# A change to a kernel

A Trainium2 kernel in raw Bass. Each change is traced through the code before it is run; then its result is given, and at the end why.

## The inputs

From the reference program:

~~~python
D_MODEL = 1024
BATCH = 1
SEQ = 256
DEPTH = 1
DEC_BATCH = 8
DEC_SEQ = 8
PAST_LEN = 2048
PAGE_SIZE = 128
MIX_WIDTH = D_MODEL
MOBA_HEADS = 8
MOBA_HEAD_DIM = 64
D_MOBA = MOBA_HEADS * MOBA_HEAD_DIM
MOBA_BLOCK = 256
MOBA_TOPK = 3
Q_BLOCK = 32
ROPE_THETA = 500000.0
ROPE_DIMS = MOBA_HEAD_DIM // 4
GLA_HEADS = 4
GLA_DK = 64
GLA_DV = 128
D_GLA_K = GLA_HEADS * GLA_DK
D_GLA = GLA_HEADS * GLA_DV
GLA_GATE_RANK = 16
GLA_GATE_NORM = 16.0
GLA_CHUNK = 64
D_FF = 2816
N_SUBLAYERS = 3
ALPHA = (2.0 * DEPTH) ** 0.25
BETA = (8.0 * DEPTH) ** -0.25
LN_EPS = 1e-5
RMS_EPS = 1e-6
MIX_COLS = (D_MOBA, D_MOBA, D_MOBA, D_GLA_K, D_GLA_K, D_GLA, D_GLA, GLA_GATE_RANK)
MIX_SPLITS = tuple(int(s) for s in np.cumsum(MIX_COLS)[:-1])
D_MIX_IN = int(sum(MIX_COLS))
kernel_name = 'hybrid_moba_gla_macaron_step'
_drawn_inputs = setup_inputs
def setup_inputs(seed: int = 0) -> dict:
    key = jax.random.key(seed)
    ks = jax.random.split(key, 21)
    n_pages = PAST_LEN // PAGE_SIZE
    n_phys = (DEC_BATCH * n_pages * 5) // 4
    def nrm(k, shape, scale):
        return jax.random.normal(k, shape, jnp.float32) * scale
    page_table = jax.random.permutation(ks[5], n_phys)[:DEC_BATCH * n_pages]
    page_table = page_table.reshape(DEC_BATCH, n_pages).astype(jnp.int32)
    return {
        'x_prompt': nrm(ks[0], (BATCH, SEQ, D_MODEL), 1.0),
        'x_sample': nrm(ks[1], (DEC_BATCH, DEC_SEQ, D_MODEL), 1.0),
        'cache_k': nrm(ks[2], (DEPTH, n_phys, PAGE_SIZE, MOBA_HEADS, MOBA_HEAD_DIM), 1.0),
        'cache_v': nrm(ks[3], (DEPTH, n_phys, PAGE_SIZE, MOBA_HEADS, MOBA_HEAD_DIM), 1.0),
        'state_gla': nrm(ks[4], (DEPTH, DEC_BATCH, GLA_HEADS, GLA_DK, GLA_DV), 1.0),
        'page_table': page_table,
        'c_prompt': nrm(ks[6], (BATCH, D_MODEL), 1.0),
        'c_sample': nrm(ks[7], (DEC_BATCH, D_MODEL), 1.0),
        'w_ada': nrm(ks[8], (DEPTH, D_MODEL, 3 * N_SUBLAYERS * D_MODEL), 0.5 * D_MODEL ** -0.5),
        'b_ada': nrm(ks[9], (DEPTH, 3 * N_SUBLAYERS * D_MODEL), 0.01),
        'ln_g': 1.0 + nrm(ks[10], (DEPTH, N_SUBLAYERS, D_MODEL), 0.01),
        'ln_b': nrm(ks[11], (DEPTH, N_SUBLAYERS, D_MODEL), 0.01),
        'w_ffn1_in': nrm(ks[12], (DEPTH, D_MODEL, 2 * D_FF), D_MODEL ** -0.5),
        'w_ffn1_out': nrm(ks[13], (DEPTH, D_FF, D_MODEL), BETA * D_FF ** -0.5),
        'w_mix_in': nrm(ks[14], (DEPTH, D_MODEL, D_MIX_IN), D_MODEL ** -0.5),
        'w_gk_up': nrm(ks[15], (DEPTH, GLA_GATE_RANK, D_GLA_K), GLA_GATE_RANK ** -0.5),
        'b_gk': nrm(ks[16], (DEPTH, D_GLA_K), 0.1),
        'gla_norm_g': 1.0 + nrm(ks[17], (DEPTH, GLA_DV), 0.01),
        'w_mix_out': nrm(ks[18], (DEPTH, MIX_WIDTH, D_MODEL), BETA * MIX_WIDTH ** -0.5),
        'w_ffn2_in': nrm(ks[19], (DEPTH, D_MODEL, 2 * D_FF), D_MODEL ** -0.5),
        'w_ffn2_out': nrm(ks[20], (DEPTH, D_FF, D_MODEL), BETA * D_FF ** -0.5),
    }
def setup_inputs(seed=0):
    import zlib
    import numpy as np
    out = dict(_drawn_inputs(seed))
    spreads = {}
    factors = {'ln_g': 3.106, 'gla_norm_g': 200.0, 'cache_v': 15.89, 'ln_b': 5.512, 'cache_k': 4.979}
    for name, (base, spread) in spreads.items():
        noise = np.random.default_rng([zlib.crc32(name.encode()), seed]).standard_normal(out[name].shape)
        drawn = base * np.exp(spread * noise) if base else spread * noise
        out[name] = __import__('jax').numpy.asarray(drawn.astype(out[name].dtype))
    for name, factor in factors.items():
        out[name] = (out[name] * factor).astype(out[name].dtype)
    return out
~~~

## The kernel

This version passes the check below. Parts that the changes do not touch are left out, as marked.

~~~python
from contextlib import ExitStack
import numpy as np
import concourse.bass as bass
from concourse import mybir
F32 = mybir.dt.float32
F32R = mybir.dt.float32r
I32 = mybir.dt.int32
ALU = mybir.AluOpType
ACT = mybir.ActivationFunctionType
X_AXIS = mybir.AxisListType.X
P = 128
D = 1024
KT = D // P
S = 256
NB, T = 8, 8
NS = NB * T
N = S + NS
TILES = [(0, P), (P, P), (S, NS)]
FF = 2816
FC = FF // P
H, HD = 8, 64
HP = H // 2
# ... lines 23 to 32 left out
NM = 9
NC = 1 + NB
ALPHA = 2.0 ** 0.25
LN_EPS, RMS_EPS = 1e-5, 1e-6
NEG = -1e30
STORED_MIX = 6
WORK = 9088
NPAIR = NB // 2
RING = 16
GROUPS = RING // 4
QR = H * T
CQ, CK, CV, CQG, CKG, CVG, CGG = 0, 4, 8, 12, 14, 16, 20
NCH = 24
SLOT = 2048
# ... lines 47 to 52 stand in the diff
        return 32
    return 32 * sum(1 for m in range(n % R, n + 1, R) if not MO <= m < MO + 2)
def is_ada(n):
    return n < F1 or (F1 <= n < O1 and (n - F1) % 2 == 1) or A2 <= n < MI
ADA_AT = {n: m for m, n in enumerate([n for n in range(END) if is_ada(n)])}
PAIR_AT = [0, 2, 1, 3] + list(range(4, 18))
WSLOTS = [n for n in range(END) if not is_ada(n)]
WPOS = {n: i for i, n in enumerate(WSLOTS)}
PARTS = [0 if is_ada(n) else 1 for n in range(END)]
def wbuf(n):
    return WPOS[n] % 2
def before_refill(n):
    return WSLOTS[WPOS[n] - 2] + 1 if WPOS[n] >= 2 else 0
def rounded(s, k):
# ... lines 67 to 69 left out
def mix_fills(k):
    fills = []
    if 3 <= k <= 6:
        fills += [("po", k - 3)]
# ... lines 74 to 94 left out
PAGE_GROUPS = [("k", 0, j, bi) for j in range(4) for bi in range(2)]
# ... lines 96 to 112 left out
for _i in range(NPAIR):
    _m = 4 * _i + 3
    FILLS += point_fills(_m) + point_fills(_m + 1)
    if _i:
        PAGE_GROUPS += [("v", _i - 1, g, 1) for g in range(4)]
        FILLS += [("pick", _i - 1)]
    FILLS += [("p", _i, q) for q in range(5)]
    for _j in range(4):
        if _i + 1 < NPAIR:
            PAGE_GROUPS += [("k", _i + 1, _j, bi) for bi in range(2)]
            FILLS += ([("own", _i + 1)] if _j == 3 else []) + key_fills(_i + 1, _j)
            FILLS += point_fills(_m + 2 + _j) if _j < 2 else []
        PAGE_GROUPS += [("v", _i, _j, 0)]
PAGE_GROUPS += [("v", NPAIR - 1, g, 1) for g in range(4)]
FILLS += [("pick", NPAIR - 1)]
GROUP_AT = {key: n for n, key in enumerate(PAGE_GROUPS)}
# ... lines 129 to 132 left out
def place_groups():
    queue, last, buf, before = [(MI + x) % R for x in range(R)] + [IN_H], {}, [], []
    for n in range(len(PAGE_GROUPS)):
# ... lines 136 to 165 left out
def shape_constants():
    p = np.arange(P)
    parts = {}
    parts["ident"] = np.eye(P)
    parts["comb"] = (np.arange(NC)[None] == p[:, None] % 32).astype(float)
    parts["mean"] = np.full((P, P), 1.0 / D)
    parts["gmean"] = np.full((P, P), 1.0 / GV)
    parts["eps"] = np.full((P, 1), LN_EPS)
# ... lines 174 to 180 left out
    parts["rot"] = rot
# ... lines 182 to 189 left out
    parts["cos"], parts["sin"] = cos, sin
# ... lines 191 to 193 left out
    parts["causal"] = np.concatenate([c1, c2], 1)
    c_, bi_, hh_, t_ = p // 32, p // 16 % 2, p // 8 % 2, p % 8
    own = np.full((P, NPAIR, NS), NEG)
    for r in range(P):
        for i in range(NPAIR):
            b = 2 * i + bi_[r]
            own[r, i, b * T:b * T + t_[r] + 1] = 0.0
    parts["own"] = own.reshape(P, -1)
    f = np.arange(4 * HD)[None]
    parts["diag"] = ((f // P == bi_[:, None]) & (f // HD % 2 == hh_[:, None])).astype(float)
    f = np.arange(HP * 2 * T)[None]
    parts["sel"] = ((f // 16 == c_[:, None]) & (f // 8 % 2 == bi_[:, None]) & (f % 8 == t_[:, None])).astype(float)
    tie = (np.arange(NBLK)[None, :] < np.arange(NBLK)[:, None]).astype(float)
    parts["tie"] = np.broadcast_to(tie.reshape(1, -1), (P, NBLK * NBLK))
    reset = np.ones((P, N))
    reset[:, [0] + [S + T * b for b in range(NB)]] = 0.0
    parts["reset"] = reset
# ... lines 211 to 214 left out
    parts["gmask"] = np.stack(masks, 1).reshape(P, -1).astype(float)
    parts["bmask"] = (np.arange(NB)[None] == q // T).astype(float)
    at, out = {}, []
    w = 0
    for name, a in parts.items():
# ... lines 220 to 223 left out
CAT, CTAB = shape_constants()
# ... lines 225 to 232 left out
def layer_kernel(nc, a, o):
    ctx = ExitStack()
    with ctx:
# ... lines 236 to 240 left out
        def C(name, rows=P):
            lo, hi = CAT[name]
            return cst[0:rows, lo:hi]
        with ExitStack() as weights:
            raw = sb("raw", [P, R, SLOT], F32, weights)
            wh = sb("wh", [P, 2, SLOT], F32R, weights)
            wl = sb("wl", [P, 2, SLOT], F32R, weights)
        ring = sb("ring", [P, RING, 512])
        kT = sb("kT", [P, 2, HP, 512])
        prob = sb("prob", [P, PAST])
        PT = sb("PT", [P, NPAGE, P])
        X = sb("X", [P, KT, N])
        Z = sb("Z", [P, KT, N])
# ... lines 254 to 256 left out
        Hh = sb("Hh", [P, KT, N], F32R)
        Hl = sb("Hl", [P, KT, N], F32R)
# ... lines 259 to 273 left out
        Qz = sb("Qz", [P, NB, HP, 32])
        knew = sb("knew", [P, HP, NS])
        vnew = sb("vnew", [P, H * HD])
        with ExitStack() as ffn:
            Gh = sb("Gh", [P, FC, N], F32R, ffn)
            Gl = sb("Gl", [P, FC, N], F32R, ffn)
        with ExitStack() as ends:
            sq = sb("sq", [P, 2, 2, N], F32, ends)
            xn = sb("xn", [P, 3, D], F32, ends)
            crow = sb("crow", [NC, D], F32, ends)
            csig = sb("csig", [NC, D], F32, ends)
            prow = sb("prow", [NPRM, P], F32, ends)
            scaled = sb("scaled", [P, KT, N], F32, ends)
        with ExitStack() as mixer:
            M = sb("M", [P, NCH, N], F32, mixer)
            W = sb("W", [P, WORK], F32, mixer)
# ... lines 290 to 297 stand in the diff
                return v.rearrange("p (k f) -> p k f", k=KT)
            if kind == "ffn_out":
                return v[:, 0:11 * P].rearrange("p (k f) -> p k f", k=11)
            raise ValueError(kind)
        def raw_view(n):
            if n == MO:
                return M[:, :, :].rearrange("p c n -> p (c n)")[:, 0:SLOT]
            return W[:, 0:SLOT] if n == MO + 1 else raw[:, n % R, :]
        def landing(n):
            return landed_mo[n - MO] if MO <= n < MO + 2 else landed[n % R]
        def page_at(b, j):
            if b == IN_H:
                half = (pages_h, pages_l)[j // 2][:, HP:KT, :].rearrange("p c n -> p (c n)")
                return half[:, 512 * (j % 2):512 * (j % 2) + 512]
# ... lines 312 to 348 left out
        own_mask = C("own").rearrange("p (i s) -> p i s", i=NPAIR)
# ... lines 350 to 355 left out
        used = sem("used")
# ... lines 357 to 362 left out
        out_read = sem("out_read")
# ... lines 364 to 376 left out
        go_sq, go_r, go_o, go_hi, go_done = sem("go_sq"), sem("go_r"), sem("go_o"), sem("go_hi"), sem("go_done")
# ... lines 378 to 398 left out
        class At:
            def __init__(self, n0=0, i=0, step=0):
                self.n0, self.i = n0 + i * step, None
            def __call__(self, f, off=0):
                return f(self.n0 + off)
# ... lines 404 to 407 left out
        def _(sp):
# ... lines 409 to 412 left out
            mix_out = a["w_mix_out"].rearrange("(k p) f -> p k f", p=P)
            def wait_used(n):
                kind, i, g, bi = PAGE_GROUPS[n]
# ... lines 416 to 419 left out
            def wait_free(t):
                n = t.n0
                if n == MO:
                    wait_used(LAST_GROUP[IN_M])
                elif n == MO + 1:
                    wait_used(LAST_GROUP[IN_W])
                elif MO + 2 <= n < F2 + 2:
                    wait_used(LAST_GROUP[n % R])
                elif n >= R and is_ada(n - R):
                    sp.wait_ge(used, n - R + 1)
                elif n >= R:
                    sp.wait_ge(lo_ready, t(split_through, -R))
            def load_wide(t, src, c):
                c = c if isinstance(c, int) else sp.snap(c)
                dst = raw_view(t.n0).rearrange("p (k f) -> p k f", k=KT)
                wait_free(t)
                for ks in (slice(0, 4), slice(4, 8)):
                    sp.dma_start(dst[:, ks, :], src[:, ks, bass.ds(c, 256)]).then_inc(landing(t.n0), 16)
            def load_ada(n):
                turn, half = divmod(ADA_AT[n], 2)
                pair = PAIR_AT[turn]
                dst = raw[:, n % R, :].rearrange("p (k f) -> p k f", k=4)
                wait_free(At(n))
                for x in range(2):
                    sp.dma_start(dst[:, 2 * x:2 * x + 2, :],
                                 ada[:, 4 * half + 2 * x:4 * half + 2 * x + 2, 512 * pair:512 * pair + 512]
                                 ).then_inc(landed[n % R], 16)
            def load_ffn_in(t, src, c):
                c = c if isinstance(c, int) else sp.snap(c)
                dst = raw[:, t.n0 % R, :].rearrange("p (a k f) -> p a k f", a=2, k=KT)
                wait_free(t)
                for h in range(2):
                    sp.dma_start(dst[:, h, :, :], src[:, :, h, bass.ds(c, P)]).then_inc(landed[t.n0 % R], 16)
            def load_ffn_out(t, src, half, c):
                c = c if isinstance(c, int) else sp.snap(c)
                dst = raw[:, t.n0 % R, 0:11 * P].rearrange("p (k f) -> p k f", k=11)
                wait_free(t)
                for lo, hi in ((0, 6), (6, 11)):
                    sp.dma_start(dst[:, lo:hi, :], src[:, 11 * half + lo:11 * half + hi, bass.ds(c, P)]
                                 ).then_inc(landed[t.n0 % R], 16)
            def load_pages(n):
                kind, i, g, bi = PAGE_GROUPS[n]
# ... lines 462 to 467 left out
                if GROUP_BEFORE[n] is not None:
                    wait_used(GROUP_BEFORE[n])
                elif b == IN_H:
                    sp.wait_ge(used, MI + 12)
                elif b == IN_M:
                    sp.wait_ge(tp_filled, FILL_AT[("po", 3)] + 1)
# ... lines 474 to 492 left out
                    load_ffn_in(At(F1 + 2 * j, i, 4), ffn_in[0], i * 256 + P * j)
                    load_ada(F1 + 4 * i + 2 * j + 1)
                if i == 1:
                    sp.dma_start(cst[:, EARLY:], a["ctab"][:, EARLY:]).then_inc(s_cst, 16)
                    sp.dma_start(wrg[:, :, :], a["w_mix_in"][:, MIX - RANK:MIX].rearrange("(k p) f -> p k f", p=P)
                                 ).then_inc(s_gla, 16)
                    sp.dma_start(wgk[:, :], a["w_gk_up"]).then_inc(s_gla, 16)
                    sp.dma_start(pages[:, :], a["page_table"]).then_inc(s_pg, 16)
            for i in range(4):
                for j in range(4):
                    load_ffn_out(At(O1 + j, i, 4), ffn_out[0], j % 2, i * 256 + P * (j // 2))
            for k in range(6):
                load_ada(A2 + k)
            for n in range(12):
# ... lines 507 to 515 stand in the diff
            for k in range(2):
                load_ffn_in(At(F2 + k), ffn_in[1], P * k)
            for i in range(5):
                for j in range(4):
                    load_ffn_in(At(F2 + 2 + j, i, 4), ffn_in[1], i * 512 + P * (2 + j))
            for i in range(4):
                for j in range(4):
                    load_ffn_out(At(O2 + j, i, 4), ffn_out[1], j % 2, i * 256 + P * (j // 2))
            for n, (half, t) in enumerate(Y_GROUPS):
                t0, tn = TILES[t]
                if n in Y_ON_ACT:
                    sp.wait_ge(y_act, y_copies(n, True))
                else:
                    sp.wait_ge(y_dve, y_copies(n, False))
                fs = slice(512 * half, 512 * half + 512)
                dst = o["y_prompt"][t0:t0 + tn, fs] if t < 2 else o["y_sample"][:, fs]
                sp.dma_start(dst, xn[0:tn, t, fs]).then_inc(y_stored, 16)
# ... lines 533 to 535 left out
        def _(pe):
            ident = C("ident")
            def wait_high(t):
                pe.wait_ge(hi_ready, t(split_through))
            def wait_low(t):
                pe.wait_ge(lo_ready, t(split_through))
            def product(out, t, high, low, xh, xl, start, stop, low_waited):
# ... lines 543 to 548 left out
                for k, w in enumerate(low):
                    m = pe.matmul(out, w, xh[k], start=False, stop=stop and k == last)
                return m
            def first_slot(t, kind, b0, s):
                vh, vl = split_view(wh, t.n0, kind), split_view(wl, t.n0, kind)
# ... lines 554 to 556 left out
                for h in range(2):
                    for k in range(KT):
# ... lines 559 to 561 left out
                        pe.matmul(B[b0 + h][:, 0:N], part(vh, h, k), Hh[:, k, :], start=(k == 0), stop=False)
                        pe.matmul(B[b0 + h][:, 0:N], part(vh, h, k), Hl[:, k, :], start=False, stop=False)
                wait_low(t)
                for h in range(2):
                    for k in range(KT):
                        m = pe.matmul(B[b0 + h][:, 0:N], part(vl, h, k), Hh[:, k, :], start=False, stop=(k == KT - 1))
                m.then_inc(used, 1)
            def pair_slot(t, kind, b0):
                vh, vl = split_view(wh, t.n0, kind), split_view(wl, t.n0, kind)
                wait_high(t)
                xh, xl = [Hh[:, k, :] for k in range(KT)], [Hl[:, k, :] for k in range(KT)]
                for h in range(2):
                    if kind == "ffn_in":
                        high, low = [vh[:, h, k, :] for k in range(KT)], [vl[:, h, k, :] for k in range(KT)]
                    else:
# ... lines 577 to 582 stand in the diff
                wait_high(t)
                ks = range(11 * half, 11 * half + 11)
                product(B[bank][:, 0:N], t, [vh[:, k, :] for k in range(11)], [vl[:, k, :] for k in range(11)],
                        [Gh[:, k, :] for k in ks], [Gl[:, k, :] for k in ks],
                        half == 0, half == 1, False).then_inc(used, 1)
            def ada_slot(n):
                pair, half = divmod(ADA_AT[n], 2)
                v = raw[:, n % R, :].rearrange("p (k f) -> p k f", k=4)
                if half == 0 and pair >= 2:
                    pe.wait_ge(ada_row, pair - 1)
                pe.wait_ge(landed[n % R], landed_need(n))
                for k in range(4):
                    m = pe.matmul(B[4 + pair % 2][32 * k:32 * k + 32, :], cpk[:, 4 * half + k, :], v[:, k, :],
                                  start=(half == 0), stop=(half == 1))
                m.then_inc(used, 1)
# ... lines 598 to 604 left out
            def hidden_out(base, read):
                for i in range(4):
                    for j in range(4):
                        if j % 2 == 0:
                            pe.wait_ge(out_read, i * 2 + (read + j // 2 - 1))
# ... lines 610 to 629 left out
            def x_tile(k):
                if k == 2:
                    pe.wait_ge(out_read, 1)
# ... lines 633 to 660 left out
            for i in range(11):
                for j in range(2):
                    pe.wait_ge(out_read, i * 2 + (READ["F1"] + j - 1))
                    if i == 0 and j == 0:
                        first_slot(At(F1), "ffn_in", 0, 0)
                    else:
                        pair_slot(At(F1 + 4 * i + 2 * j), "ffn_in", 2 * j)
# ... lines 668 to 672 left out
            hidden_out(O1, READ["O1"])
# ... lines 674 to 683 left out
            pe.wait_ge(out_read, READ["MI"])
            def turn_bank(key):
                n, m = FILL_AT[key], BEFORE[FILL_AT[key]]
                if m is not None:
# ... lines 688 to 694 left out
            def wait_dve(key):
                pe.wait_ge(tp_dve, dve_through(FILL_AT[key]))
# ... lines 697 to 700 left out
            def turn_keys(i, j, bi):
                at = wait_pages(("k", i, j, bi))
                for p in range(4):
                    bank = turn_bank(("k", i, j, bi, p))
                    for c in range(HP):
                        m = pe.transpose(bank[:, c * P:(c + 1) * P], at[p][:, c * P:(c + 1) * P], ident)
                    m.then_inc(tp_filled, 1)
            def scores(i, j):
                if 4 * i + j >= 2:
                    pe.wait_ge(s_act, 4 * i + j - 1)
                for bi in range(2):
                    wait_act(("k", i, j, bi, 3))
                    wait_dve(("k", i, j, bi, 3))
                    for c in range(HP):
# ... lines 715 to 717 left out
            def own_scores(i):
                bank = turn_bank(("own", i))
                for bi in range(2):
                    for c in range(HP):
# ... lines 722 to 735 left out
            def values(i, bi, g):
# ... lines 737 to 745 left out
                for p in range(4):
                    for c in range(HP):
# ... lines 748 to 750 left out
                if g == 3:
                    wait_dve(("p", i, 4))
                    for c in range(HP):
# ... lines 754 to 756 left out
            def pick_heads(i):
                bank = turn_bank(("pick", i))
                pe.wait_ge(om_ready, i + 1)
                for bi in range(2):
                    m = pe.matmul(bank[:, 0:HP * 2 * T], om[:, bi * P:(bi + 1) * P], C("sel"), start=(bi == 0),
                                  stop=(bi == 1))
                m.then_inc(tp_filled, 1)
            def prompt_scores(h):
                bank = turn_bank(("ps", h))
                rows = slice(HD * (h % 2), HD * (h % 2) + HD)
# ... lines 767 to 775 left out
            def prompt_values(c):
                bank = turn_bank(("po", c))
                wait_act(("pt", 2 * c + 1))
                for hh in range(2):
                    o_ = bank[HD * hh:HD * hh + HD, :]
                    vs, pT = slice((2 * c + hh) * HD, (2 * c + hh + 1) * HD), ppT[hh]
# ... lines 782 to 785 left out
            def level(lv):
# ... lines 787 to 789 left out
                for t in tiles:
                    t0 = TILES[t][0]
                    i0 = t0 if lv < 5 else P
                    for h in range(GH):
                        rows = slice(GK * (h % 2), GK * (h % 2) + GK)
# ... lines 795 to 799 left out
                if lv == 0:
                    banks = [turn_bank(("ga2", odd)) for odd in range(2)]
                    for h in range(GH):
                        rows = slice(GK * (h % 2), GK * (h % 2) + GK)
# ... lines 804 to 807 left out
            def gla_out(h):
# ... lines 809 to 812 left out
                rows, c, vs = slice(GK * (h % 2), GK * (h % 2) + GK), h // 2, slice(h * GV, (h + 1) * GV)
# ... lines 814 to 817 left out
                for b in range(NB):
                    bs = slice(S + T * b, S + T * (b + 1))
# ... lines 820 to 837 left out
            def state_prompt():
                bank = turn_bank(("sp",))
                wait_act(("kd", 0))
                for c in range(GP):
                    cs = slice(c * 256, (c + 1) * 256)
# ... lines 843 to 846 left out
            def state_sample(b):
                bank = turn_bank(("ss", b))
                pe.wait_ge(km_ready, b + 1)
                for c in range(GP):
                    cs = slice(c * 256, (c + 1) * 256)
# ... lines 852 to 879 left out
            def gates():
# ... lines 881 to 883 left out
                for k in range(KT):
                    pe.matmul(rg[0:RANK, 0:N], wrgh[:, k, :], Hh[:, k, :], start=(k == 0), stop=False)
                    pe.matmul(rg[0:RANK, 0:N], wrgh[:, k, :], Hl[:, k, :], start=False, stop=False)
                    m = pe.matmul(rg[0:RANK, 0:N], wrgl[:, k, :], Hh[:, k, :], start=False, stop=(k == KT - 1))
# ... lines 888 to 894 left out
            def rotate(c):
                pe.wait_ge(out_read, READ["MI"] + c // 2 + 1)
# ... lines 897 to 904 left out
            def gap(n):
# ... lines 906 to 917 left out
                if n == 8:
                    pe.wait_ge(out_read, READ["MI"] + 8)
                    turn_back("nv", CV)
                if n == 10:
                    pe.wait_ge(out_read, READ["MI"] + 10)
                    turn_back("nvg", CVG)
            first_slot(At(MI), "wide", 0, 1)
            gap(0)
            for n in range(1, 12):
                pe.wait_ge(out_read, READ["MI"] + n - 1)
                pair_slot(At(MI + n), "wide", 2 * (n % 2))
                gap(n)
            pe.wait_ge(out_read, READ["MI"] + 12)
# ... lines 931 to 951 left out
            scores(0, 3)
            for i in range(NPAIR):
                m0 = 4 * i + 3
                point(m0)
                if i:
                    for g in range(4):
                        values(i - 1, 1, g)
                point(m0 + 1)
                if i:
                    pick_heads(i - 1)
                turn_probs(i)
                for j in range(4):
                    if i + 1 < NPAIR:
                        if j == 3:
# ... lines 966 to 985 stand in the diff
            pe.wait_ge(out_read, READ["F2"])
            first_slot(At(F2), "ffn_in", 0, 2)
            pair_slot(At(F2 + 1), "ffn_in", 2)
            for i in range(5):
                for j in range(4):
                    pe.wait_ge(out_read, i * 4 + (READ["F2"] + j + 1))
                    pair_slot(At(F2 + 2 + j, i, 4), "ffn_in", 2 * (j % 2))
            pe.wait_ge(g_ready, 2 * FC)
            hidden_out(O2, READ["O2"])
            norm_mean(2)
            norm_var(2)
            keep_busy(B[2], 6)
            for n, (half, t) in enumerate(Y_GROUPS):
# ... lines 999 to 1005 left out
        def _(act):
# ... lines 1007 to 1009 left out
            def high(t):
                n = t.n0
                act.wait_ge(landing(n), landed_need(n))
                if before_refill(n):
                    act.wait_ge(used, before_refill(n))
                act_(wh[:, wbuf(n), :], raw_view(n)).then_inc(hi_ready, 1)
            def round_input(s, lo=0, hi=KT):
                src = scaled if s else Z
                act.wait_ge(hs_ready, s + 1 + (1 if s or lo else 0))
                act_(Hh[:, lo:hi, S:N], src[:, lo:hi, S:N]).then_inc(hh_ready, 1)
                for k in range(lo, hi):
                    act.wait_ge(h_ready, KT * s + k + 1)
                    if s:
                        act_(Hh[:, k, 0:S], src[:, k, 0:S], ACT.Identity, bias=mod[:, 3 * s * KT + k, 0:1]
                             ).then_inc(hh_ready, 1)
                    else:
                        act_(Hh[:, k, 0:S], src[:, k, 0:S]).then_inc(hh_ready, 1)
# ... lines 1027 to 1043 left out
            def ada_rows(pair, last):
                act.wait_ge(used, last + 1)
# ... lines 1046 to 1061 left out
            for i in range(11):
                for j in range(2):
                    act.wait_ge(used, F1 + 4 * i + 2 * j + 1)
                    act.wait_ge(out_read, i * 2 + (READ["F1"] + j - 1))
# ... lines 1066 to 1083 left out
            def keys_act(i, j, bi):
                for p in range(4):
                    key = ("k", i, j, bi, p)
                    if on_act(key):
# ... lines 1088 to 1090 left out
                        else:
                            act.wait_ge(used, MI + 12)
                        act_(kT[:, bi, :, p * P:(p + 1) * P], tb(key).rearrange("p (c s) -> p c s", c=HP)
# ... lines 1094 to 1099 left out
            def exps(i, lo, hi):
                if lo == 0:
# ... lines 1102 to 1106 left out
                for n in range(lo, hi):
# ... lines 1108 to 1117 left out
            def out_high(i):
                wait_fill(("pick", i))
                act_(Hh[:, 0:HP, S + 2 * T * i:S + 2 * T * (i + 1)],
                     tb(("pick", i))[:, 0:HP * 2 * T].rearrange("p (c s) -> p c s", c=HP)).then_inc(o_hi, 1)
# ... lines 1122 to 1127 left out
            def prompt_high(c):
                wait_fill(("po", c))
                act_(Hh[:, c, 0:S], tb(("po", c))[:, 0:S]).then_inc(po_hi, 1)
            def prompt_turned(h):
                wait_fill(("pt", h))
                if h >= 2:
                    wait_fill(("po", h // 2 - 1))
# ... lines 1135 to 1143 left out
            def mix(k):
# ... lines 1145 to 1176 left out
                if k == 18:
                    act.wait_ge(go_o, 1)
                    act.wait_ge(v_used, v_index(2, 0, 3) + 1)
                    act_(Hh[:, HP:KT, :].rearrange("p c n -> p (c n)"), gtmp).then_inc(go_hi, 1)
            def turned_back(name, dst):
                for t, (_, tn) in enumerate(TILES):
# ... lines 1183 to 1185 left out
                    act_(dst[0:tn, t, :], tb((name, t))[0:tn, :]).then_inc(tp_act, 1)
            for n in range(12):
                act.wait_ge(used, MI + n + 1)
                c, b0 = 2 * MI_TILES[n], 2 * (n % 2)
                if n < 10:
                    act_(M[:, c, :], B[b0][:, 0:N]).then_inc(act_step, 1)
                    step.k += 1
                    act_(M[:, c + 1, :], B[b0 + 1][:, 0:N]).then_inc(out_read, 1)
# ... lines 1194 to 1206 left out
                if n == 4:
                    act.wait_ge(roped, 4)
                    act.wait_ge(q_zero, 1)
                    for hh in range(2):
                        for bi in range(2):
                            rows = slice(HD * hh, HD * hh + HD)
                            act_(Qz[rows, :, :, :].rearrange("p (i two) c s -> p two i c s", two=2
                                                             )[:, bi, :, :, 16 * bi + T * hh:16 * bi + T * hh + T],
                                 M[rows, CQ:CQ + HP, S:N].rearrange("p c (i two t) -> p two i c t", two=2, t=T)[:, bi]
                                 ).then_inc(q_ready, 1)
                if n == 5:
                    act.wait_ge(roped, 8)
                    act_(knew[:, :, :], M[:, CK:CK + HP, S:N]).then_inc(new_ready, 1)
# ... lines 1220 to 1252 left out
            for i in range(NPAIR):
# ... lines 1254 to 1260 left out
                if i + 1 < NPAIR:
# ... lines 1262 to 1267 left out
            act.wait_ge(s_out, 8 * NPAIR)
            high(At(MO))
            high(At(MO + 1))
            out_high(NPAIR - 1)
            for k in range(4):
                high(At(MO + k + 2))
# ... lines 1274 to 1276 left out
            for k in range(2):
                act.wait_ge(used, F2 + k + 1)
                act_(sg[:, k, :], B[2 * k][:, 0:N], ACT.Sigmoid).then_inc(sig_ready, 1)
                high(At(F2 + k + 2))
            for i in range(5):
                for j in range(4):
                    act.wait_ge(used, At(F2 + 2 + j, i, 4)(lambda m: m + 1))
                    act.wait_ge(out_read, i * 4 + (READ["F2"] + j + 1))
# ... lines 1285 to 1295 left out
                b = PRM_AT["ln_b"] + 2 * KT + k
                act_(X[:, k, :], X[:, k, :], ACT.Identity, bias=prmT[:, b:b + 1]).then_inc(x_final, 1)
            for n in Y_ON_ACT:
                half, t = Y_GROUPS[n]
                tn = TILES[t][1]
                act.wait_ge(y_T, n + 1)
                act_(xn[0:tn, t, 512 * half:512 * (half + 1)], Y_BANKS[n][0:tn, :]).then_inc(y_act, 1)
        @block.vector
        def _(dve):
            step = Steps(dve, dve_step)
            def f32(v):
                return v.bitcast(F32)
            def low(t):
                n = t.n0
# ... lines 1310 to 1316 stand in the diff
                bias = prmT[:, lo:hi].unsqueeze(2).broadcast_to([P, hi - lo, NC])
                step(dve.tensor_tensor(mod[:, lo:hi, :], src, bias, ALU.add))
            def scale_vec(m):
                v = mod[:, m * KT:(m + 1) * KT, :]
                step(dve.tensor_scalar(v, v, 1.0, None, ALU.add))
            def gate_vec(m, w):
                v = mod[:, m * KT:(m + 1) * KT, :]
                step(dve.tensor_scalar(v, v, 1.0, w, ALU.add, ALU.mult))
            def samples(m):
                return mod[:, m * KT:(m + 1) * KT, 1:NC].unsqueeze(3).broadcast_to([P, KT, NB, T])
            def fuse_affine(s):
                sc, sh = mod[:, (3 * s + 1) * KT:(3 * s + 2) * KT, :], mod[:, 3 * s * KT:(3 * s + 1) * KT, :]
                lo = (s - 1) * KT
                g, b = [prmT[:, PRM_AT[name] + lo:PRM_AT[name] + lo + KT].unsqueeze(2).broadcast_to([P, KT, NC])
# ... lines 1331 to 1334 left out
            def modulate(s, lo=0, hi=KT):
                dst = scaled if s else Z
                ds = dst[:, lo:hi, S:N].rearrange("p k (b t) -> p k b t", b=NB)
                src = (Z if s else X)[:, lo:hi, S:N]
                if s:
                    r = rstd[:, S:N].unsqueeze(1).broadcast_to([P, KT, NS])
                    step(dve.tensor_tensor(dst[:, :, S:N], src, r, ALU.mult))
                    src = dst[:, :, S:N]
                step(dve.tensor_tensor(ds, src.rearrange("p k (b t) -> p k b t", b=NB), samples(3 * s + 1)[:, lo:hi],
                                       ALU.mult))
                dve.tensor_tensor(ds, ds, samples(3 * s)[:, lo:hi], ALU.add).then_inc(hs_ready, 1)
                def prompt(k):
                    sc = mod[:, (3 * s + 1) * KT + k, 0:1]
                    if s:
                        m = dve.scalar_tensor_tensor(out=dst[:, k, 0:S], in0=Z[:, k, 0:S], scalar=sc, in1=rstd[:, 0:S],
                                                     op0=ALU.mult, op1=ALU.mult)
                    else:
                        m = dve.tensor_scalar(dst[:, k, 0:S], X[:, k, 0:S], sc, mod[:, k, 0:1], ALU.mult, ALU.add)
                    m.then_inc(h_ready, 1)
                def rest(k):
                    dve.wait_ge(hh_ready, rounded(s, k))
                    hh = f32(Hh[:, k, 0:S])
                    if s:
                        m = dve.scalar_tensor_tensor(out=Hl[:, k, 0:S], in0=dst[:, k, 0:S],
                                                     scalar=mod[:, 3 * s * KT + k, 0:1], in1=hh, op0=ALU.add,
                                                     op1=ALU.subtract)
                    else:
                        m = dve.tensor_tensor(Hl[:, k, 0:S], dst[:, k, 0:S], hh, ALU.subtract)
                    m.then_inc(hl_ready, 1)
                prompt(lo)
                prompt(lo + 1)
                dve.wait_ge(hs_ready, s + 1 + (1 if s or lo else 0))
                dve.wait_ge(hh_ready, rounded(s, lo) - 1)
                dve.tensor_tensor(Hl[:, lo:hi, S:N], dst[:, lo:hi, S:N], f32(Hh[:, lo:hi, S:N]), ALU.subtract
                                  ).then_inc(hl_ready, 1)
                for k in range(lo, hi):
                    dve.wait_ge(h_ready, KT * s + k + 1)
                    rest(k)
                    if k + 2 < hi:
# ... lines 1374 to 1379 left out
            def residual(k, bank, g, last, done):
                one = lambda v: v.rearrange("p o n -> p (o n)")
                if isinstance(k, int):
                    zk, xk = Z[:, k, :], X[:, k, :]
                    gp, gs = mod[:, g * KT + k, 0:1], mod[:, g * KT + k, 1:NC]
                else:
                    zk, xk = one(Z[:, bass.ds(k, 1), :]), one(X[:, bass.ds(k, 1), :])
                    gp = one(mod[:, bass.ds(k + g * KT, 1), 0:1])
                    gs = one(mod[:, bass.ds(k + g * KT, 1), 1:NC])
                step(dve.tensor_scalar(zk[:, 0:S], bank[:, 0:S], gp, None, ALU.mult))
                m = dve.tensor_tensor(zk[:, S:N].rearrange("p (b t) -> p b t", b=NB),
                                      bank[:, S:N].rearrange("p (b t) -> p b t", b=NB),
                                      gs.unsqueeze(2).broadcast_to([P, NB, T]), ALU.mult)
                if last:
                    m.then_inc(out_read, 1)
                    dve.wait_ge(out_read, done)
                else:
                    step(m)
                dve.scalar_tensor_tensor(out=zk, in0=xk, scalar=ALPHA, in1=zk, op0=ALU.mult, op1=ALU.add
                                         ).then_inc(z_ready, 1)
            def norm(s, between=lambda: None):
                two = lambda v: v.unsqueeze(1).broadcast_to([P, 2, N])
                dve.wait_ge(mean_ready, s + 1)
                for j in range(4):
                    zj = Z[:, 2 * j:2 * j + 2, :]
                    dve.tensor_tensor(zj, zj, two(MEAN), ALU.subtract).then_inc(d_ready, 1)
# ... lines 1406 to 1409 left out
            def hidden(k, j, read):
                step(dve.tensor_tensor(hf[:, j, :], sg[:, j, :], B[2 * j][:, 0:N], ALU.mult))
                dve.tensor_tensor(hf[:, j, :], hf[:, j, :], B[2 * j + 1][:, 0:N], ALU.mult).then_inc(out_read, 1)
                dve.wait_ge(out_read, read)
                if isinstance(k, int):
                    gh, gl = Gh[:, k, :], Gl[:, k, :]
                else:
                    gh, gl = [v[:, bass.ds(k, 1), :].rearrange("p o n -> p (o n)") for v in (Gh, Gl)]
                step(dve.tensor_copy(gh, hf[:, j, :]))
                dve.tensor_tensor(gl, hf[:, j, :], f32(gh), ALU.subtract).then_inc(g_ready, 1)
# ... lines 1420 to 1422 left out
            dve.tensor_copy(prmT[:, :], B[1][:, 0:NPRM]).then_inc(out_read, 1)
            dve.wait_ge(out_read, 1)
            for lo, hi in ((0, KT // 2), (KT // 2, KT)):
                dve.wait_ge(ada_comb, 4 if lo else 2)
                add_bias(7 if lo else 6, NC * lo, lo, hi)
                add_bias(7 if lo else 6, NC * (KT + lo), KT + lo, KT + hi)
                scale = mod[:, KT + lo:KT + hi, :]
                step(dve.tensor_scalar(scale, scale, 1.0, None, ALU.add))
                dve.wait_ge(x_copied, hi)
                modulate(0, lo, hi)
            low(At(F1))
            low(At(F1 + 2))
            for i in range(11):
                for j in range(2):
                    dve.wait_ge(sig_ready, i * 2 + (j + 1))
                    hidden(i * 2 + j, j, i * 2 + (READ["F1"] + j + 1))
                    low(At(F1 + 2 * j + 4 if 2 * i + j < 20 else O1 + j, i if 2 * i + j < 20 else 0, 4))
# ... lines 1440 to 1447 left out
            dve.tensor_tensor(wrgl[:, :, :], wrg[:, :, :], f32(wrgh[:, :, :]), ALU.subtract).then_inc(rg_lo, 1)
            for i in range(4):
                for j in range(4):
                    if j % 2:
                        dve.wait_ge(used, At(O1 + j, i, 4)(lambda m: m + 1))
                        residual(i * 2 + j // 2, B[j // 2], 2, True, i * 2 + (READ["O1"] + j // 2 + 1))
                    if 4 * i + j < 14:
                        low(At(O1 + j + 2, i, 4))
            norm(0)
            modulate(1)
            low(At(MI))
            low(At(MI + 1))
# ... lines 1460 to 1469 left out
            def keys_dve(i, j, bi):
                for p in range(4):
                    key = ("k", i, j, bi, p)
                    if not on_act(key):
# ... lines 1474 to 1476 left out
                        dve.tensor_copy(kT[:, bi, :, p * P:(p + 1) * P], tb(key).rearrange("p (c s) -> p c s", c=HP)
# ... lines 1478 to 1484 left out
            def own(i):
                n = FILL_AT[("own", i)]
                wait_fill(("own", i))
                dst = prob_own[:, 0:NS]
                dve.tensor_tensor(dst, tb(("own", i))[:, 0:NS], own_mask[:, i, :], ALU.add).then_inc(tp_dve, 1)
                dve.wait_ge(tp_dve, dve_through(n))
                dve.tensor_reduce(bmax[:, NBLK:NBLK + 1], dst, X_AXIS, ALU.max).then_inc(own_ready, 1)
# ... lines 1492 to 1515 left out
            def probs_dve(i, q):
# ... lines 1517 to 1519 left out
                if q < 4:
                    dst, src = PT[:, 4 * q:4 * q + 4, :], tb(("p", i, q)).rearrange("p (k s) -> p k s", k=4)
                else:
                    dst, src = PT_own, tb(("p", i, q))[:, 0:P]
                dve.tensor_copy(dst, src).then_inc(tp_dve, 1)
# ... lines 1525 to 1531 left out
            def out_low(i):
                dve.wait_ge(o_hi, i + 1)
                ts = slice(S + 2 * T * i, S + 2 * T * (i + 1))
                dve.tensor_tensor(Hl[:, 0:HP, ts], tb(("pick", i))[:, 0:HP * 2 * T].rearrange("p (c s) -> p c s", c=HP),
                                  f32(Hh[:, 0:HP, ts]), ALU.subtract).then_inc(tp_dve, 1)
# ... lines 1537 to 1555 left out
            def prompt_low(c):
                dve.wait_ge(po_hi, c + 1)
                dve.tensor_tensor(Hl[:, c, 0:S], tb(("po", c))[:, 0:S], f32(Hh[:, c, 0:S]), ALU.subtract
                                  ).then_inc(tp_dve, 1)
            PS = GK ** -0.5
            def level_diff(lv):
# ... lines 1562 to 1569 left out
                m = dve.tensor_tensor(v[0], v[1], ref, ALU.subtract)
# ... lines 1571 to 1585 left out
            def level_masks(lv):
                mk = gmask[:, lv, :].unsqueeze(1).unsqueeze(1).broadcast_to([P, 2, GP, P])
                dst = att[:, 0:2, :, :]
                for odd in range(2):
# ... lines 1590 to 1592 left out
                    to = (masked if lv else dst).rearrange("p t (h two) i -> p two t h i", two=2)[:, odd]
# ... lines 1594 to 1604 left out
                else:
                    dve.tensor_tensor(dst, dst, masked, ALU.add).then_inc(att_ready, 1)
# ... lines 1607 to 1624 left out
            def state_new(b):
                wait_fill(("ss", b))
                src = tb(("ss", b)).rearrange("p (c h v) -> p c h v", c=GP, h=2)
                for h in range(2):
                    rows = slice(GK * h, GK * h + GK)
# ... lines 1630 to 1634 left out
            def mix(k):
# ... lines 1636 to 1643 left out
                if k == 12:
                    wait_fill(("po", 3))
# ... lines 1646 to 1648 left out
                    step(dve.tensor_tensor(tD[:, :, 0:S], bb[:, :, 0:S], bb[:, :, S - 1:S].broadcast_to([P, 2, S]),
                                           ALU.subtract))
                    bs = bb[:, :, S:N].rearrange("p c (b t) -> p c b t", b=NB)
                    dve.tensor_tensor(tD[:, :, S:N].rearrange("p c (b t) -> p c b t", b=NB), bs,
                                      bs[:, :, :, T - 1:T].broadcast_to([P, 2, NB, T]), ALU.subtract).then_inc(kd_diff, 1)
# ... lines 1654 to 1676 left out
                if k == 19:
                    dve.wait_ge(go_hi, 1)
                    dve.tensor_tensor(Hl[:, HP:KT, :].rearrange("p c n -> p (c n)"), gtmp,
                                      f32(Hh[:, HP:KT, :]).rearrange("p c n -> p (c n)"), ALU.subtract
                                      ).then_inc(go_done, 1)
# ... lines 1682 to 1697 left out
            def gates_out():
                dve.wait_ge(g_ln, 1)
                step(dve.tensor_scalar(tD[:, :, :], tD[:, :, :], 0.0, None, ALU.min))
                step(dve.tensor_tensor(tD[:, :, :], tD[:, :, :], tQ[:, :, :], ALU.subtract))
                for c in range(GP):
                    step(dve.tensor_tensor_scan(bb[:, c, :], C("reset"), tD[:, c, :], 0.0, ALU.mult, ALU.add))
            for n in range(12):
# ... lines 1705 to 1711 left out
                if n < 10:
                    low(At(MI + n + 2))
                else:
                    for h in range(2):
# ... lines 1716 to 1718 left out
                        if h:
                            m.then_inc(out_read, 1)
                            dve.wait_ge(out_read, READ["MI"] + n + 1)
# ... lines 1722 to 1729 left out
                if n == 5:
                    dve.wait_ge(out_read, READ["MI"] + 6)
# ... lines 1732 to 1753 left out
            for i in range(NPAIR):
# ... lines 1755 to 1762 left out
                    out_low(i - 1)
                probs_dve(i, 0)
                probs_dve(i, 1)
                totals(i)
                probs_dve(i, 4)
                if i + 1 < NPAIR:
                    for j in range(4):
                        if j == 3:
                            own(i + 1)
                        keys_dve(i + 1, j, 0)
                        keys_dve(i + 1, j, 1)
                        if j < 2:
                            point(m0 + 2 + j)
# ... lines 1776 to 1789 stand in the diff
            modulate(2)
            for k in range(2):
                dve.wait_ge(sig_ready, FC + k + 1)
                hidden(k, k, READ["F2"] + k + 1)
                low(At(F2 + k + 2))
            for i in range(5):
                for j in range(4):
                    dve.wait_ge(sig_ready, i * 4 + (FC + 3 + j))
                    hidden(i * 4 + (2 + j), j % 2, i * 4 + (READ["F2"] + 3 + j))
                    low(At(F2 + 4 + j, i, 4))
                    if i < 2:
                        stream(1, 4 * i + j)
            for i in range(3):
                for j in range(4):
                    if j % 2:
                        dve.wait_ge(used, At(O2 + j, i, 4)(lambda m: m + 1))
                        residual(i * 2 + j // 2, B[j // 2], 8, True, i * 2 + (READ["O2"] + j // 2 + 1))
                    low(At(O2 + j + 2, i, 4))
            low(At(O2 + 14))
            dve.wait_ge(used, O2 + 14)
            residual(6, B[0], 8, True, READ["O2"] + 7)
            low(At(O2 + 15))
            dve.wait_ge(used, O2 + 16)
            residual(7, B[1], 8, True, READ["O2"] + 8)
# ... lines 1814 to 1896 left out
~~~

## The check

Each version is built for the chip and then run in the instruction-level simulator with its race detector on. The run must end, and the outputs must be finite and agree with the reference within bounds. A version can fail by a data race, a semaphore race, a deadlock, NaN or inf, wrong values, a read of memory that it has not written, or a refusal by the build. The simulator fills memory that was never written with NaN and refuses most reads of bytes that still belong to an earlier tile.

## Change 1, to the kernel above

~~~diff
--- before.py
+++ after.py
@@ -47,6 +47,8 @@
 R = 4
 A1, F1, O1, A2, MI, MO, F2, O2, END = 0, 8, 52, 68, 74, 86, 90, 112, 128
 MI_TILES = [0, 1, 2, 3, 6, 7, 4, 5, 8, 9, 10, 11]
+EARLY_SLOT = (2, 1)
+MO_BANKS = [0, 3, 5, 0]
 READ = {"F1": 1, "O1": 23, "MI": 31, "MO": 43, "F2": 47, "O2": 69}
 def landed_need(n):
     if MO <= n < MO + 2:
@@ -290,8 +292,11 @@
             small = sb("small", [P, 192], F32, mixer)
         B = [ctx.enter_context(nc.psum_tensor(f"B{i}", [P, 512], F32)) for i in range(8)]
         OB = 2
+        low_mo = Gh[:, :, :].rearrange("p c n -> p (c n)")[:, SLOT:2 * SLOT]
         def split_view(t, n, kind):
             v = t[:, wbuf(n), :]
+            if n == MO + 1 and t is wl:
+                v = low_mo
             if kind == "ffn_in":
                 return v.rearrange("p (a k f) -> p a k f", a=2, k=KT)
             if kind == "wide":
@@ -507,9 +512,9 @@
                 load_wide(At(MI + n), mix_in, 256 * MI_TILES[n])
             sp.wait_ge(s_pg, 16)
             for n in range(len(PAGE_GROUPS)):
-                if n in (len(PAGE_GROUPS) - 4, len(PAGE_GROUPS) - 2):
-                    k = 0 if n == len(PAGE_GROUPS) - 4 else 1
-                    load_wide(At(MO + k), mix_out, 256 * k)
+                for k in range(2):
+                    if n == len(PAGE_GROUPS) - 8 + 3 * k:
+                        load_wide(At(MO + k), mix_out, 256 * k)
                 load_pages(n)
             for k in range(2, 4):
                 load_wide(At(MO + k), mix_out, 256 * k)
@@ -577,6 +582,31 @@
                         fs = slice(h * P, (h + 1) * P)
                         high, low = [vh[:, k, fs] for k in range(KT)], [vl[:, k, fs] for k in range(KT)]
                     m = product(B[b0 + h][:, 0:N], t, high, low, xh, xl, True, True, h == 1)
+                m.then_inc(used, 1)
+            def early_slot(k):
+                t = At(MO + k)
+                vh, vl = split_view(wh, t.n0, "wide"), split_view(wl, t.n0, "wide")
+                parts = [(c, 0, N) for c in range(HP, KT)] + [(c, 0, S) for c in range(HP)]
+                wait_high(t)
+                for h in range(2):
+                    for c, lo, hi in parts:
+                        out, w = B[MO_BANKS[k] + h][:, lo:hi], vh[:, c, h * P:(h + 1) * P]
+                        pe.matmul(out, w, Hh[:, c, lo:hi], start=(c == HP), stop=False)
+                        pe.matmul(out, w, Hl[:, c, lo:hi], start=False, stop=False)
+                wait_low(t)
+                for h in range(2):
+                    for c, lo, hi in parts:
+                        pe.matmul(B[MO_BANKS[k] + h][:, lo:hi], vl[:, c, h * P:(h + 1) * P], Hh[:, c, lo:hi],
+                                  start=False, stop=False)
+            def late_slot(k):
+                t = At(MO + k)
+                vh, vl = split_view(wh, t.n0, "wide"), split_view(wl, t.n0, "wide")
+                for h in range(2):
+                    out, fs = B[MO_BANKS[k] + h][:, S:N], slice(h * P, (h + 1) * P)
+                    for c in range(HP):
+                        pe.matmul(out, vh[:, c, fs], Hh[:, c, S:N], start=False, stop=False)
+                        pe.matmul(out, vh[:, c, fs], Hl[:, c, S:N], start=False, stop=False)
+                        m = pe.matmul(out, vl[:, c, fs], Hh[:, c, S:N], start=False, stop=(c == HP - 1))
                 m.then_inc(used, 1)
             def hidden_slot(t, half, bank):
                 vh, vl = split_view(wh, t.n0, "ffn_out"), split_view(wl, t.n0, "ffn_out")
@@ -966,20 +996,26 @@
                             own_scores(i + 1)
                         turn_keys(i + 1, j, 0)
                         turn_keys(i + 1, j, 1)
+                    if i == NPAIR - 1 and j == EARLY_SLOT[0]:
+                        pe.wait_ge(go_done, 1)
+                        wait_dve(("po", HP - 1))
+                        early_slot(0)
                     values(i, 0, j)
                     if i + 1 < NPAIR:
                         if j < 2:
                             point(m0 + 2 + j)
                         scores(i + 1, j)
             for g in range(4):
+                if g == EARLY_SLOT[1]:
+                    early_slot(1)
                 values(NPAIR - 1, 1, g)
             pick_heads(NPAIR - 1)
-            pe.wait_ge(go_done, 1)
             wait_dve(("pick", NPAIR - 1))
-            for k in range(4):
-                if k >= 2:
-                    pe.wait_ge(out_read, READ["MO"] + k - 1)
-                pair_slot(At(MO + k), "wide", 2 * (k % 2))
+            late_slot(0)
+            late_slot(1)
+            pair_slot(At(MO + 2), "wide", MO_BANKS[2])
+            pe.wait_ge(out_read, READ["MO"] + 1)
+            pair_slot(At(MO + 3), "wide", MO_BANKS[3])
             norm_mean(1)
             norm_var(1)
             keep_busy(B[2], 12)
@@ -1310,7 +1346,8 @@
                 dve.wait_ge(hi_ready, t(split_through))
                 if before_refill(n):
                     dve.wait_ge(used, before_refill(n))
-                dve.tensor_tensor(wl[:, wbuf(n), :], raw_view(n), f32(wh[:, wbuf(n), :]), ALU.subtract
+                dst = low_mo if n == MO + 1 else wl[:, wbuf(n), :]
+                dve.tensor_tensor(dst, raw_view(n), f32(wh[:, wbuf(n), :]), ALU.subtract
                                   ).then_inc(lo_ready, 1)
             def add_bias(bank, col, lo, hi):
                 src = B[bank][:, col:col + NC * (hi - lo)].rearrange("p (m c) -> p m c", c=NC)
@@ -1776,14 +1813,14 @@
                         if j < 3:
                             block_values(i + 1, j)
             low(At(MO))
+            low(At(MO + 1))
             own_heads(NPAIR - 1)
             out_low(NPAIR - 1)
-            low(At(MO + 1))
             dve.wait_ge(stored, STORED_MIX * 16)
             for k in range(4):
                 dve.wait_ge(used, MO + k + 1)
-                residual(2 * k, B[2 * (k % 2)], 5, False, None)
-                residual(2 * k + 1, B[2 * (k % 2) + 1], 5, True, READ["MO"] + k + 1)
+                residual(2 * k, B[MO_BANKS[k]], 5, False, None)
+                residual(2 * k + 1, B[MO_BANKS[k] + 1], 5, True, READ["MO"] + k + 1)
                 if k < 3:
                     low(At(MO + k + 2))
             norm(1, lambda: low(At(F2 + 1)))
~~~

### Trace

1. The diff, hunk by hunk.
- Constants `EARLY_SLOT = (2, 1)` and `MO_BANKS = [0, 3, 5, 0]`.
- `low_mo` is flat elements 2048:4096 of `Gh`; `split_view` returns it for `wl` when n == MO + 1.
- SP loads MO at group len-8 and MO+1 at len-5 (before: len-4 and len-2).
- `early_slot` and `late_slot` are new PE code: B0/B1 for k=0 and B3/B4 for k=1, with semaphore `used` only in the late one.
- The PE tail puts early 0 before `values(3,0,2)` and early 1 before `values(3,1,1)`, then late 0, late 1, MO+2 in B5/B6 and MO+3 in B0/B1.
- DVE `low` writes `low_mo` for MO+1, and `low(MO+1)` moves above `own_heads(3)`.
- The residuals read `MO_BANKS`.

2. Memory under the weights. The `weights` stack closes before `ring` is made. raw is 4·8192 = 32768 B, wh 16384 B, wl 16384 B: 65536 B. ring is 32768 B, kT 16384 B, prob 8192 B and PT 8192 B: 65536 B. So, by allocation order, wh[b] lies on kT[b], wl[0] on prob and wl[1] on PT. Slots before MO outside the ada set: 22 + 16 + 12 = 50, so wbuf(MO) = 0 and wbuf(MO+1) = 1.

3. Does the low part of MO+1 overwrite PT while `values(3,1,1..3)` still read it? It would in wl[1]. `low_mo` sends it elsewhere, and both the DVE writer and the PE reader take that name. MO+3 goes back to wl[1]; `before_refill` waits for `used` >= MO+2, an increment on the last matmul of `late_slot(1)`. TensorE matmuls complete in program order, so the PT reads are over. MO+2 rewrites wh[0] and wl[0] after `used` >= MO+1, from `late_slot(0)`, the last reader of both.

4. Does `low(MO)` destroy prob too soon, now that its load is earlier? DVE has already done `probs_dve(3, 4)`, which needs fill p4, the last transpose of `turn_probs(3)`. `high(MO)` and `high(MO+1)` rewrite kT behind `s_out >= 8 * NPAIR`, an unchanged guard whose increments are in left-out lines; all scores precede the final values.

5. Memory under `low_mo`. `Gh`, the `ends` tensors and `M` begin at the same place. `low_mo` is bytes 8192 to 16384, which is M flat 2048:4096, chunks 6.4 to 12.8: part of CK, all CV, part of CQG. The MO raw data is M 0:2048, so the two do not meet. xn (bytes 5120 to 17408) and scaled are rewritten only after `used` passes MO+2. dtype is F32R, as for wl, and 2048 elements fit the `wide` view of 8·256. The first write is DVE's subtraction, before the PE read through `lo_ready`.

6. Does anything still read M chunks 6 to 12 when DVE writes them? `knew` copies CK for the samples at n == 5, and CV is turned at `gap(8)`. DVE reaches the tail after its GLA work. The wait on `stored` now follows this write; it also followed `low(MO+1)` in its old wl form. Whether a store reads that part of M is in left-out lines. Nothing printed shows one.

7. SP positions. The last eight groups are v(3,0,0..3) and v(3,1,0..3). Load MO waits for `LAST_GROUP[IN_M]` before loading len-8; load MO+1 waits for `LAST_GROUP[IN_W]` before len-5. Can SP wait on a group it has not loaded? Only if the placement put M at len-8 or later, or W at len-5 or later. The old positions required merely less than len-4 and less than len-2. `place_groups` is left out, so this stays an open deadlock risk. If the placements are early enough, the awaited groups are consumed before early 0 or early 1, because no later load is needed for them.

8. Cycles through the engines. Early 0 needs high(MO) and low(MO). ACT's tail is s_out, high(MO), high(MO+1), then `out_high(3)`. DVE's tail is low(MO), low(MO+1), then `own_heads(3)`. The moved `low(MO+1)` comes before the DVE work that needs all values; had it stayed behind `own_heads`, early 1 would have closed a cycle. In the new order neither low waits for later values.

9. Operands of early 0. Chunks 4 to 7 over 0:320 need go_done: ACT writes Hh and raises go_hi, then DVE writes Hl and raises go_done. Chunks 0 to 3 over 0:256 need `wait_dve(("po", 3))`, after `prompt_low(3)`, itself after `po_hi`. Both waits stand before early 0 and serve early 1 too. The sample columns S:N of chunks 0 to 3, still being written by `out_high(3)`, are disjoint. Late slots follow `wait_dve(("pick", 3))`, and out_low comes after o_hi.

10. Sums and written bits. Per half: start=True at c == 4 over 0:N sets bits in all 320 columns. Its Hl product has start=False, then chunks 5 to 7 over N and 0 to 3 over S accumulate. The low products repeat the same eight parts. Late adds three products for each of chunks 0 to 3 over 64 columns. Each of 8 chunks gets high·Hh, high·Hl and low·Hh exactly once everywhere. Columns 0:S never get stop=True; the Trainium skill's PSUM page states last_mm has no observable effect on hardware. start clears only its own bank, so values in B2 do not disturb B0/B1 or B3/B4.

11. Banks against other users. Before early 1, values(3,0,0..3) have run with their PT waits, `wait_dve(("p", i, 4))` at g == 3 included, so p fills have been copied out. The pick(3) fill must not be in 0, 1, 3 or 4; the bank map is left out. If it is in 5 or 6, MO+2 starts only after the DVE read of pick. Score reads in B0/B1, if there, precede high(MO) on ACT and the DVE work behind go_done.

12. Reuse at the end. MO+3 writes B0/B1 after out_read >= 44, slot 0's second residual; the first residual's reads precede it. Slot 1's banks B3/B4 are free once MO+3's low is present, since DVE issues `low(MO+3)` after that residual and its waits. Whether `norm_mean(1)` may start while DVE still reads B5/B6 rests on left-out lines, and so does the mean's bank; this closes if it is another one. F2 waits for out_read 47 = 43 + 4.

13. Weighing. Arithmetic, the operand waits and DVE order all close on printed lines. What remains rests on left-out lines, among them M/W page groups, the stores from M, the pick bank and the mean bank. No certain fault emerged. The riskiest new access is the PT-sparing write of `low_mo` into M, supported by the DVE tail position and by both sides using `low_mo`. The forecast is a pass, with deadlock at the earlier MO loads as the leading alternative.

Verdict before the run: it passes the check (chance of passing: 70 in 100).

### Result

The version passed the check.

## Why change 1 passed

A near version read memory that it had not written, or went out of bounds:

~~~text
RuntimeError: Attempt to read data for sbuf tensor PT (id: 13) accessed memory that's potentially conflicting with
  - wl (line 239, 
~~~

From that version to this one:

~~~diff
--- before.py
+++ after.py
@@ -293,6 +293,9 @@
         B = [ctx.enter_context(nc.psum_tensor(f"B{i}", [P, 512], F32)) for i in range(8)]
         OB = 2
+        low_mo = Gh[:, :, :].rearrange("p c n -> p (c n)")[:, SLOT:2 * SLOT]
         def split_view(t, n, kind):
             v = t[:, wbuf(n), :]
+            if n == MO + 1 and t is wl:
+                v = low_mo
             if kind == "ffn_in":
                 return v.rearrange("p (a k f) -> p a k f", a=2, k=KT)
@@ -1344,5 +1347,6 @@
                 if before_refill(n):
                     dve.wait_ge(used, before_refill(n))
-                dve.tensor_tensor(wl[:, wbuf(n), :], raw_view(n), f32(wh[:, wbuf(n), :]), ALU.subtract
+                dst = low_mo if n == MO + 1 else wl[:, wbuf(n), :]
+                dve.tensor_tensor(dst, raw_view(n), f32(wh[:, wbuf(n), :]), ALU.subtract
                                   ).then_inc(lo_ready, 1)
             def add_bias(bank, col, lo, hi):
~~~

The weak point is PT. `raw`, `wh` and `wl` take 65536 bytes per partition, and so do `ring`, `kT`, `prob` and `PT` after their stack closes. By allocation order wl[1], the last 8192 bytes, lies on PT.

`EARLY_SLOT = (2, 1)` puts `early_slot(1)` before `values(NPAIR - 1, 1, g)` for g = 1, 2, 3, which still read PT. `early_slot(1)` needs the low part of MO + 1, so DVE must write that part before those reads. `wbuf(MO + 1)` is 1, so the ordinary destination would be PT.

`dst = low_mo if n == MO + 1 else wl[:, wbuf(n), :]` sends the write elsewhere, and `if n == MO + 1 and t is wl` makes PE read it there. `low_mo` is bytes 8192 to 16384 of the region shared with M, beyond the raw weights of MO in M elements 0 to 2047. Slot MO + 3 returns to wl[1] only after `used` reaches MO + 2, raised by `late_slot(1)` behind the last PT read.

The near version differs only in these lines. Its message names a read of `PT` against `wl`, which fits exactly. The rule comes from the message: the simulator refuses most reads through a tensor, here `PT`, of bytes that another tensor, here `wl`, has taken over. The reuse of the bytes is in the code.

The trace in hindsight. Steps 2 and 3 decided it: they placed wl[1] on PT and named `low_mo` as what spares `values(3,1,1..3)`. 

Step 7 left a deadlock risk in the unprinted page placement; the completed run settles that for this version. Steps 6, 11 and 12 rested on left-out lines: the stores from M, the pick bank and the mean bank. The simulator met no conflict there, though a chip run is not run. Step 11 tested the p fills against slot 1 only; the high products of `early_slot(0)` in B0 and B1 start before `wait_low`, and the bank map that decides this is not printed. Step 8's cycle behind `own_heads` also rests on left-out lines and is not run.

To carry over. When weight work is moved ahead of the last reads of a buffer that shares bytes with the weight slots, work out which slot half lies on that buffer, and check that both the writer and the reader use the substitute storage.
